# A change to a kernel

A Trainium2 kernel in Tile. Each change is traced through the code before it is run; then its result is given, and at the end why.

## The inputs

From the reference program:

~~~python
D_MODEL = 1024
BATCH = 1
SEQ = 512
DEPTH = 1
HEAD_DIM = 64
ROPE_THETA = 500000.0
ROT_DIM = HEAD_DIM // 4
Q_BLOCK = 128
NEG_INF = -1e30
DIFF_HEADS = 4
DIFF_QK_DIM = HEAD_DIM
DIFF_V_DIM = 2 * HEAD_DIM
MLA_HEADS = 8
MLA_Q_RANK = 384
MLA_KV_RANK = 256
MLA_NOPE_DIM = 64
MLA_ROPE_DIM = 32
MLA_V_DIM = 64
DIL_PATTERNS = ((128, 1), (512, 4), (2048, 16))
DIL_GROUPS = len(DIL_PATTERNS)
DIL_HEADS = 4
DIL_QK_DIM = HEAD_DIM
DIL_V_DIM = 2 * HEAD_DIM
BRANCH_A = DIFF_HEADS * DIFF_V_DIM
BRANCH_B = MLA_HEADS * MLA_V_DIM
BRANCH_C = DIL_HEADS * DIL_V_DIM
N_BRANCHES = 3
IN_SIZES = (DIFF_HEADS * 2 * DIFF_QK_DIM, DIFF_HEADS * 2 * DIFF_QK_DIM, DIFF_HEADS * DIFF_V_DIM,
            MLA_Q_RANK, MLA_KV_RANK, MLA_ROPE_DIM,
            DIL_GROUPS * DIL_HEADS * DIL_QK_DIM, DIL_GROUPS * DIL_HEADS * DIL_QK_DIM,
            DIL_GROUPS * DIL_HEADS * DIL_V_DIM,
            N_BRANCHES * D_MODEL)
IN_WIDTH = int(sum(IN_SIZES))
N_EXPERTS = 16
TOP_K = 2
~~~

The reference program's inputs, by name, type and shape:

~~~text
x: float32 [1, 512, 1024]
positions: int32 [1, 512]
ln_in_g: float32 [1024]
ln_in_b: float32 [1024]
w_in: float32 [1, 1024, 8352]
b_gate: float32 [1, 3072]
lam_q1: float32 [1, 64]
lam_k1: float32 [1, 64]
lam_q2: float32 [1, 64]
lam_k2: float32 [1, 64]
diff_norm_g: float32 [1, 128]
mla_q_norm_g: float32 [1, 384]
mla_kv_norm_g: float32 [1, 256]
w_mla_qb: float32 [1, 384, 768]
w_mla_kvb: float32 [1, 256, 1024]
w_branch_a: float32 [1, 512, 1024]
w_branch_b: float32 [1, 512, 1024]
w_branch_c: float32 [1, 512, 1024]
w_out: float32 [1, 1024, 1024]
ln1_g: float32 [1, 1024]
ln1_b: float32 [1, 1024]
router_w: float32 [1024, 16]
router_bias: float32 [16]
w_exp_gate: float32 [1, 16, 1024, 256]
w_exp_up: float32 [1, 16, 1024, 256]
w_exp_down: float32 [1, 16, 256, 1024]
w_sh_gate: float32 [1, 1024, 256]
w_sh_up: float32 [1, 1024, 256]
w_sh_down: float32 [1, 256, 1024]
ln2_g: float32 [1, 1024]
ln2_b: float32 [1, 1024]
~~~

## The kernel

This version passes the check below. Parts that the changes do not touch are left out, as marked.

~~~python
import math
from contextlib import ExitStack
import concourse.bass as bass
import concourse.tile as tile
from concourse import mybir
from concourse._compat import with_exitstack
import concourse._compat as _compat
def _warn_once_fixed(msg, *args, **kwargs):
    pass
_compat.warn_once_per_call_stack = _warn_once_fixed
_compat.log.warn_once_per_call_stack = _warn_once_fixed
try:
    import concourse.bass as _b
    _b.log.warn_once_per_call_stack = _warn_once_fixed
except Exception:
    pass
F32 = mybir.dt.float32
FR = mybir.dt.float32r
BF = mybir.dt.bfloat16
I32 = mybir.dt.int32
AF = mybir.ActivationFunctionType
OP = mybir.AluOpType
AX = mybir.AxisListType
PSUM = bass.MemoryType.PSUM
DRAM = bass.MemoryType.DRAM
D = 1024
S = 512
NT = 4
KB = 8
NE = 16
NL = 2
CAP = 128
ALPHA = 2.0 ** 0.25
LAM_INIT = 0.8 - 0.6 * math.exp(-0.0)
WCH = 2048
NEG = -1e30
THETA = 500000.0
PLAN = "P0 P1 S0 A0 P2 S2 A1 P3 P4 S3 A2 P5 S5 A3 L0 L1 L2 N T Q0 H0 H1 Q1 H2 H3 Q2 H4 H5 Q3 H6 H7 P6 P7 S6 P8 S7 P9 C0 P10 S9 P11 S10 P12 C1 P13 S12 P14 S13 P15 C2 P16 S15 P17 S16 C3"
ORDER = ("u0 m u1 P20 P21 P30 a0 A0 P22 g0 P31 a1 A1 P23 g1 P32 T0 a2 A2 P33 b g2 a3 T1 A3 R0 M0 g3 R1 c T2 s0 N0 R2 f0 s1 T3 M1 R3 r N1 M2 f1 "
         "h0 N2 k o0 M3 i0 f2 h1 o1 N3 i1 S10 X f3 h2 S11 h3")
AFTER = {0: "o2 i2", 2: "D0", 4: "D1", 6: "D2", 8: "D3"}
class Recorder:
    def __init__(self, engine, ops):
        self.engine, self.ops = engine, ops
    def __getattr__(self, name):
        return lambda *a, **k: self.ops.append(lambda: getattr(self.engine, name)(*a, **k))
class Body:
    def __init__(self, ctx, tc, a, stop=None, dbg=None, cap=CAP):
        self.ctx, self.tc, self.nc, self.a = ctx, tc, tc.nc, a
        self.stop, self.dbg, self.cap = stop, dbg or {}, cap
        self.alt = 0
    def dump(self, name, ap):
        if name in self.dbg:
            self.nc.sync.dma_start(self.dbg[name], ap)
    def recip_sqrt(self, pool, v, eps, n):
        steps = self.recip_sqrt_steps(pool, v, eps, n)
        while True:
            try:
                next(steps)
            except StopIteration as r:
                return r.value
    def recip_sqrt_steps(self, pool, v, eps, n):
        nc = self.nc
        ve = pool.tile([128, n], F32, name="rs_v", bufs=4)
        y = pool.tile([128, n], F32, name="rs_y", bufs=4)
        t = pool.tile([128, n], F32, name="rs_t", bufs=4)
# ... lines 67 to 77 left out
        return y
    def mm3(self, out, lh, ll, rh, rl, start, stop):
        nc = self.nc
        nc.tensor.matmul(out, lh, rh, start=start, stop=False)
        nc.tensor.matmul(out, lh, rl, start=False, stop=False)
        nc.tensor.matmul(out, ll, rh, start=False, stop=stop)
    def slot_tile(self, kind):
        n = self.wn[kind]
        self.wn[kind] = (n + 1) % sum(b[kind] for _, *b in self.wps)
        for pool, *b in self.wps:
            if n < b[kind]:
                return pool.tile([128, self.wlen], FR if kind in (1, 2) else F32, name=f"w{kind}", bufs=b[kind])
            n -= b[kind]
    def wpools(self, wlen, *pools):
        self.wlen, self.wps, self.wn = wlen, list(pools), [0, 0, 0, 0]
    def wstart(self, src, n, kind=0):
        raw = self.slot_tile(kind)
        self.nc.sync.dma_start(raw[:, :n], src)
        return raw
    def wsplit(self, raw, n, steps=1, eng=None):
        hi, lo = self.slot_tile(1), self.slot_tile(2)
        for i in range(0, n, n // steps):
            cs = slice(i, i + n // steps)
            self.split(hi[:, cs], lo[:, cs], raw[:, cs], eng)
        return hi, lo
    def wload(self, src, n):
        return self.wsplit(self.wstart(src, n), n)
    def split(self, hi, lo, src, eng=None):
        nc = self.nc
        nc.scalar.activation(hi, src, AF.Copy)
        (eng or nc.vector).tensor_sub(lo, src, hi.bitcast(F32))
    def evac(self, out, src):
        self.alt ^= 1
        if self.alt:
            self.nc.scalar.activation(out, src, AF.Copy)
        else:
            self.nc.vector.tensor_copy(out, src)
    def mm_bank(self):
        return self.ps.tile([128, 512], F32, name="mm", bufs=2)
    def tr_bank(self):
        return self.ps.tile([128, 512], F32, name="tr", bufs=2)
    def sc_bank(self):
        return self.ps.tile([128, 512], F32, name="sc", bufs=2)
    def pv_bank(self):
        return self.ps.tile([128, 512], F32, name="pv", bufs=1)
    def consts(self):
        nc, tc, ctx = self.nc, self.tc, self.ctx
        cp = self.cp = ctx.enter_context(tc.tile_pool(name="consts", bufs=1))
        self.wctx = ExitStack()
        self.wp = self.wctx.enter_context(tc.tile_pool(name="w", bufs=2))
        self.wpools(1024, (self.wp, 2, 3, 3, 0))
        self.ps = ctx.enter_context(tc.tile_pool(name="psum", bufs=1, space=PSUM))
        self.dp = ctx.enter_context(tc.tile_pool(name="dram", bufs=1, space=DRAM))
        self.pos = cp.tile([128, NT], I32, name="pos")
        nc.gpsimd.dma_start(self.pos, self.a["positions"])
        self.inv = cp.tile([128, 24], F32, name="inv")
        nc.gpsimd.dma_start(self.inv, self.a["inv_freq"].to_broadcast([128, 24]))
        self.jp = cp.tile([128, 128], I32, name="jp")
        nc.gpsimd.iota(self.jp, pattern=[[1, 128]], base=0, channel_multiplier=-1)
        self.idf = cp.tile([128, 128], F32, name="idf")
        nc.vector.tensor_scalar(self.idf, self.jp, 0.0, None, op0=OP.is_equal)
        self.idr = cp.tile([128, 128], FR, name="idr")
        nc.vector.tensor_scalar(self.idr, self.jp, 0.0, None, op0=OP.is_equal)
    def rope_tables(self):
        nc, cp = self.nc, self.cp
        W = 24
        posf = cp.tile([128, NT], F32, name="posf")
# ... lines 145 to 147 left out
        for n in ("ang", "k", "kh", "kl", "t", "u", "cos", "sin"):
            f[n] = (cp if n in ("cos", "sin") else self.t0).tile([128, NT, W], F32, name="rp_" + n)
        v = nc.vector
        sh = [128, NT, W]
        v.tensor_tensor(f["ang"], posf[:, :, None].to_broadcast(sh), inv[:, None, :].to_broadcast(sh), op=OP.mult)
        def rnd(out, src, scale):
            v.tensor_scalar(out, src, scale, None, op0=OP.mult)
            v.tensor_scalar(out, out, 12582912.0, None, op0=OP.add)
            v.tensor_scalar(out, out, -12582912.0, None, op0=OP.add)
# ... lines 157 to 172 left out
        PI = 3.1415925
# ... lines 174 to 180 left out
    def masks(self):
        nc, cp = self.nc, self.cp
        dm = self.jp
        mk = cp.tile([128, 9, 128], BF, name="mk")
        ta = self.t0.tile([128, 128], F32, name="mk_a")
        tb = self.t0.tile([128, 128], F32, name="mk_b")
        def band(out, lo, hi):
            nc.vector.tensor_scalar(ta, dm, float(lo), None, op0=OP.is_lt)
            nc.vector.tensor_scalar(tb, dm, float(hi), None, op0=OP.is_gt)
            nc.vector.tensor_add(ta, ta, tb)
            nc.vector.tensor_scalar(out, ta, NEG, None, op0=OP.mult)
# ... lines 192 to 199 left out
        ki = self.t0.tile([128, 128], I32, name="mk_i")
# ... lines 201 to 203 left out
    def vectors(self):
        nc, cp, a = self.nc, self.cp, self.a
        def cols(name, n):
            t = cp.tile([128, n], F32, name="v_" + name)
            nc.gpsimd.dma_start(t, a[name])
            return t
# ... lines 210 to 215 left out
        lam = self.t0.tile([128, 4, 64], F32, name="lam")
        nc.gpsimd.dma_start(lam, a["lam"].to_broadcast([128, 256]))
        pr = self.t0.tile([128, 2, 64], F32, name="lam_p")
        nc.vector.tensor_mul(pr, lam[:, 0:4:2, :], lam[:, 1:4:2, :])
        sm = cp.tile([128, 2], F32, name="lam_s")
        nc.vector.reduce_sum(sm, pr, axis=AX.X)
        nc.scalar.activation(sm, sm, AF.Exp)
        self.nlam = cp.tile([128, 1], F32, name="nlam")
        nc.vector.tensor_sub(self.nlam, sm[:, 1:2], sm[:, 0:1])
        nc.vector.tensor_scalar(self.nlam, self.nlam, -LAM_INIT, None, op0=OP.add)
        self.ones = cp.tile([128, 128], F32, name="ones")
        nc.vector.memset(self.ones, 1.0 / 128)
        self.eps6 = cp.tile([128, 1], F32, name="eps6")
        nc.vector.memset(self.eps6, 1e-6)
    def ln_norm(self, pool, x, gb):
        nc = self.nc
        st = pool.tile([128, 2, 6], F32, name="ln_st", bufs=2)
        for i in range(2):
            nc.vector.bn_stats(st[:, i, :], x[:, i * 512:(i + 1) * 512])
        mv = pool.tile([128, 2], F32, name="ln_mv", bufs=2)
        nc.vector.bn_aggr(mv, st)
        rs = self.recip_sqrt(pool, mv[:, 1:2], 1e-5, 1)
        nm = pool.tile([128, 1], F32, name="ln_nm", bufs=2)
        nc.vector.scalar_tensor_tensor(nm, mv[:, 0:1], -1.0, rs, op0=OP.mult, op1=OP.mult)
        nc.scalar.activation(x, x, AF.Identity, scale=rs, bias=nm)
        nc.vector.tensor_mul(x, x, gb[:, 0])
        nc.gpsimd.tensor_add(x, x, gb[:, 1])
    def to_T(self, x, c, hi, lo):
        nc = self.nc
        for g in range(2):
            p = self.tr_bank()
            for k in range(4):
                kb = 4 * g + k
                nc.tensor.transpose(p[:, k * 128:(k + 1) * 128], x[:, kb * 128:(kb + 1) * 128], self.idf)
            sl = slice(c * 128, (c + 1) * 128)
            pv = p.rearrange("p (a b) -> p a b", a=4)
            self.split(hi[:, 4 * g:4 * g + 4, sl], lo[:, 4 * g:4 * g + 4, sl], pv)
    def ln_in(self):
        nc, tc, a = self.nc, self.tc, self.a
        self.xctx = ExitStack()
        xp = self.xctx.enter_context(tc.tile_pool(name="xnT", bufs=1, side="right", reuse_waits="tile"))
        self.xh = xp.tile([128, KB, S], FR, name="xh")
        self.xl = xp.tile([128, KB, S], FR, name="xl")
        self.octx = ExitStack()
        self.op = self.octx.enter_context(tc.tile_pool(name="outs", bufs=1, side="right", reuse_waits="tile"))
        self.xn_dram = self.dp.tile([NT, 128, D], F32, name="xn_dram")
        with tc.tile_pool(name="ln0", bufs=1) as lp:
            xs = []
            xin = a["x"].rearrange("(i c) d -> c i d", c=NT)
            for c in range(NT):
                xt = lp.tile([128, D], F32, name="x_in", bufs=NT)
                nc.sync.dma_start(xt, xin[c])
                xs.append(xt)
            gb = lp.tile([128, 2, D], F32, name="gb")
            nc.sync.dma_start(gb, a["ln_in"].to_broadcast([128, 2 * D]))
            for c in range(NT):
                x = xs[c]
# ... lines 273 to 275 left out
    def proj(self, src, ncols, use):
        n = 4 * ncols
        W = [[t[:, :n].rearrange("p (k n) -> p k n", k=4) for t in self.wload(src[:, i * n:(i + 1) * n], n)]
             for i in range(2)]
        for c2 in range(2):
            p = self.mm_bank().rearrange("p (c n) -> p c n", c=2)
            for l in range(2):
                c = 2 * c2 + l
                for kb in range(KB):
                    sl = slice(c * 128, (c + 1) * 128)
                    self.mm3(p[:, l, :ncols], self.xh[:, kb, sl], self.xl[:, kb, sl], W[kb // 4][0][:, kb % 4, :],
                             W[kb // 4][1][:, kb % 4, :], kb == 0, kb == KB - 1)
            use(c2, p[:, :, :ncols])
    def rope(self, q, nh, off, half, coff):
        g = self.nc.gpsimd
        sh = [128, NT, nh, half]
        cs = self.cos[:, :, None, coff:coff + half].to_broadcast(sh)
        sn = self.sin[:, :, None, coff:coff + half].to_broadcast(sh)
        x1 = q[:, :, :, off:off + half]
        x2 = q[:, :, :, off + half:off + 2 * half]
        t = [self.qp.tile([128, 128], F32, name=f"rt{i}", bufs=1)[:, :NT * nh * half]
             .rearrange("p (c h d) -> p c h d", c=NT, h=nh) for i in range(4)]
        g.tensor_tensor(t[0], x1, cs, op=OP.mult)
        g.tensor_tensor(t[1], x2, sn, op=OP.mult)
        g.tensor_tensor(t[2], x2, cs, op=OP.mult)
        g.tensor_tensor(t[3], x1, sn, op=OP.mult)
        g.tensor_tensor(x1, t[0], t[1], op=OP.subtract)
        g.tensor_tensor(x2, t[2], t[3], op=OP.add)
    def qf(self):
        return self.qp.tile([128, NT, 256], F32, name="qf", bufs=3)
    def T(self):
        return self.ap.tile([128, S], FR, name="T", bufs=16)
    def V(self):
        return self.ap.tile([128, 2, NT, 128], FR, name="V", bufs=4)
    def E(self):
        return self.ap.tile([128, 768], F32, name="e", bufs=4)
    def small(self, n, name):
        return self.ap.tile([128, n], F32, name=name, bufs=6)
    def stack_T(self, u, kind):
        nc = self.nc
        hl = self.ap.tile([128, NT, 3, 64], FR, name="hl", bufs=2)
# ... lines 317 to 334 left out
        def use(c2, p):
            if n_u:
                self.evac(qf[:, 2 * c2:2 * c2 + 2, :w], p[:, :, :w])
            for i, V in enumerate(v_tiles):
                sl = slice(w + 128 * i, w + 128 * (i + 1))
                self.split(V[:, 0, 2 * c2:2 * c2 + 2, :], V[:, 1, 2 * c2:2 * c2 + 2, :], p[:, :, sl])
# ... lines 341 to 345 left out
    def stacks(self, qf, kinds):
        return [self.stack_T(qf[:, :, u, :], k) for u, k in enumerate(kinds)]
    def softmax_exp(self, src, out, nmax, scale, rsum):
        nc = self.nc
        sm = self.small(1, "sm")
        nc.scalar.activation(out, src, AF.Exp, bias=nmax, scale=scale, accum_out=sm)
        nc.vector.reciprocal(rsum, sm)
    def pt_tiles(self):
        return (self.ap.tile([128, 1536], FR, name="pth", bufs=2), self.ap.tile([128, 1536], FR, name="ptl", bufs=2))
    def p_T(self, e, l, pth, ptl):
        nc = self.nc
        p = self.tr_bank()
        for kb in range(NT):
            nc.tensor.transpose(p[:, kb * 128:(kb + 1) * 128], e[:, kb * 128:(kb + 1) * 128], self.idf)
        hv = pth[:, :1024].rearrange("p (k n) -> p k n", k=NT)[:, :, l * 128:(l + 1) * 128]
        lv = ptl[:, :1024].rearrange("p (k n) -> p k n", k=NT)[:, :, l * 128:(l + 1) * 128]
        self.split(hv, lv, p.rearrange("p (k n) -> p k n", k=NT))
# ... lines 363 to 389 left out
    def kinds(self, n):
        return ("qqqk", "kk", "")[n % 3] if n >= 6 else "" if n % 3 == 1 else "qqkk"
# ... lines 392 to 394 left out
        for half in range(2):
# ... lines 396 to 428 left out
        nc.scalar.activation(sq, ms, AF.Ln, bias=self.eps6)
        nc.scalar.activation(sq, sq, AF.Exp, scale=-0.5)
        nc.vector.scalar_tensor_tensor(o, o, self.dng, sq, op0=OP.mult, op1=OP.mult)
        nc.gpsimd.dma_start(self.out_dram[h], o)
    def latent_proj(self, i):
        if i == 0:
            t = self.cq = self.qf()
        elif i == 1:
            t = self.cq2 = self.qf()[:, :, :128]
            self.kr = self.ap.tile([128, NT, 32], F32, name="kr", bufs=1)
        else:
            t = self.ckv = self.qf()
        def use(c2, p):
            cs = slice(2 * c2, 2 * c2 + 2)
            self.evac(t[:, cs], p[:, :, :t.shape[2]])
            if i == 1:
                self.evac(self.kr[:, cs], p[:, :, 128:160])
# ... lines 446 to 448 left out
    def latent_norm(self):
        nc = self.nc
        ss = self.ap.tile([128, 3, NT], F32, name="b_ss", bufs=1)
# ... lines 452 to 457 left out
        rs = self.recip_sqrt(self.ap, ss[:, 0:2].rearrange("p a b -> p (a b)"), 1e-6, 2 * NT)
# ... lines 459 to 474 left out
    def b_proj(self, pr):
# ... lines 476 to 482 left out
        V = self.V()
# ... lines 484 to 503 left out
        scale = 96 ** -0.5
# ... lines 505 to 514 left out
        for half in range(2):
# ... lines 516 to 540 left out
    def attn_c(self, h, q, k, Vs):
        nc = self.nc
        pv = self.pv_bank()
        for half in range(2):
# ... lines 545 to 587 left out
        if h == 3:
            t = self.ap.tile([128, 1536], FR, name="pth", bufs=2)
# ... lines 590 to 595 left out
    def attention(self):
        tc = self.tc
        self.out_dram = self.dp.tile([12, 128, S], F32, name="out_dram")
        self.g_dram = self.dp.tile([3, 8, 2, 128, S], F32, name="g_dram")
        with tc.tile_pool(name="attn", bufs=1, reuse_waits="tile") as self.ap, \
                tc.tile_pool(name="qf", bufs=1, reuse_waits="tile") as self.qp:
# ... lines 602 to 610 left out
    def side_weights(self, src):
        raw = self.wp.tile([128, 1024], F32, name="graw", bufs=1)
        self.nc.sync.dma_start(raw, src)
        hi, lo = [self.wp.tile([128, 1024], FR, name=n, bufs=1) for n in ("ghi", "glo")]
        self.split(hi, lo, raw)
        return hi, lo
    def gm_bank(self):
        return self.ps.tile([128, 512], F32, name="gm", bufs=1)
    def gate(self, e, j):
        nc = self.nc
        n = 8 * e + j
        hi, lo = [t.rearrange("p (k n) -> p k n", k=KB) for t in self.side_weights(self.a["w_gate"][n])]
        p = self.gm_bank()
        for kb in range(KB):
            self.mm3(p, hi[:, kb], lo[:, kb], self.xh[:, kb], self.xl[:, kb], kb == 0, kb == KB - 1)
        t = self.ap.tile([128, S], F32, name="gt", bufs=2)
        nc.scalar.activation(t, p, AF.Tanh, scale=0.5, bias=self.hbg[:, n:n + 1])
        return t
    def store_gates(self, e):
        for j in range(8):
            self.nc.gpsimd.dma_start(self.g_dram[e, j, 0], self.gate(e, j))
    def branch_out(self, e, k):
        raw = self.ap.tile([128, S], F32, name="gt", bufs=2)
        self.nc.sync.dma_start(raw, self.out_dram[4 * e + k])
        hi, lo = [self.op.tile([128, S], FR, name=n, bufs=4) for n in ("och", "ocl")]
        self.split(hi, lo, raw)
        return hi, lo
    def branch_mm(self, p, j, w, outs, ks):
        cs = slice(j % 2 * 128, (j % 2 + 1) * 128)
        w = [t[:, :1024].rearrange("p (k n) -> p k n", k=4) for t in w]
        for k in ks:
            self.mm3(p, w[0][:, k, cs], w[1][:, k, cs], *outs[k], k == 0, k == 3)
    def gated(self, p, t, u=None):
        self.nc.vector.scalar_tensor_tensor(t, t, 1.0, p, op0=OP.add, op1=OP.mult)
        if u is not None:
            self.nc.gpsimd.tensor_add(t, t, u)
    def store_branch(self, e):
        nc = self.nc
        outs = [self.branch_out(e, k) for k in range(4)]
        for j in range(8):
            if j % 2 == 0:
                w = self.side_weights(self.a["w_br"][e, j // 2])
            t = self.ap.tile([128, S], F32, name="gt", bufs=2)
            nc.sync.dma_start(t, self.g_dram[e, j, 0])
            u = None
            if e:
                u = self.ap.tile([128, S], F32, name="gt", bufs=2)
# ... lines 658 to 662 left out
    def last_branch(self):
# ... lines 664 to 668 left out
        def begin(j):
# ... lines 670 to 675 left out
            else:
                g[j] = [self.ap.tile([128, S], F32, name="gt", bufs=2) for _ in range(2)]
# ... lines 678 to 693 left out
    def mix(self):
        nc, tc, a = self.nc, self.tc, self.a
        def pool(name, ctx=self.ctx, **kw):
            return ctx.enter_context(tc.tile_pool(name=name, bufs=1, reuse_waits="tile", **kw))
        self.lnp = pool("ln")
        self.xp = pool("xT")
        xp = pool("x1")
        self.x1 = [xp.tile([128, D], F32, name=f"x1{c}") for c in range(NT)]
        self.wp = pool("w2")
        self.wpools(WCH, (self.wp, 3, 4, 4, 1))
        self.yp = pool("ys")
# ... lines 705 to 707 left out
        self.gb1 = pool("gb1", gctx).tile([128, 2, D], F32, name="gb1")
# ... lines 709 to 714 left out
        W = {}
        self.st = [self.lnp.tile([128, 4, 6], F32, name=f"st{c}") for c in range(NT)]
        def wout(q):
            W[q] = [t.rearrange("p (k n) -> p k n", k=KB) for t in self.wsplit(raw[q], WCH, 1 if q else 4)]
        def part(q, c):
            p = self.mm_bank()
            sl = slice(c * 128, (c + 1) * 128)
            for kb in range(KB):
                self.mm3(p[:, :256], self.xh[:, kb, sl], self.xl[:, kb, sl], W[q][0][:, kb], W[q][1][:, kb], kb == 0,
                         kb == KB - 1)
            xs = self.x1[c][:, q * 256:(q + 1) * 256]
            nc.vector.scalar_tensor_tensor(xs, xs, ALPHA, p[:, :256], op0=OP.mult, op1=OP.add)
            nc.vector.bn_stats(self.st[c][:, q], xs)
# ... lines 728 to 736 left out
        self.rest = lambda: self.region(part, gctx, pool)
    def region(self, part, gctx, pool):
        nc, a = self.nc, self.a
        shw, xT, ps, hs, hT, oh, ix = [], {}, {}, {}, {}, {}, {}
# ... lines 741 to 744 left out
        def token(t, n):
# ... lines 746 to 788 left out
                def use(half, y):
                    xs = x[:, half * 512:(half + 1) * 512]
                    nc.vector.scalar_tensor_tensor(xs, xs, ALPHA, y, op0=OP.mult, op1=OP.add)
# ... lines 792 to 806 left out
            elif t == "X":
                self.exT = {0: self.x_T(self.xg.pop(0))}
            elif t == "S":
                self.esplit(n // 10, n % 10)
# ... lines 811 to 814 left out
    def run(self, order):
        for s in order.split():
            self.token(s[0], int(s[1:] or 0))
    def token(self, t, n):
        self.region_step(t, n)
    def estart(self, e, ks):
        self.eraw.setdefault(e, {}).update({k: self.wstart(self.a["w_exp"][e, k], WCH, k // 2 * 3) for k in ks})
    def esplit(self, e, k, eng=None):
        self.eW.setdefault(e, {})[k] = self.wsplit(self.eraw[e][k], WCH, eng=eng)
    def moe_loads(self):
        nc, a, rp = self.nc, self.a, self.lnp
        self.rw = rp.tile([128, KB, 16], F32, name="rw")
        nc.gpsimd.dma_start(self.rw, a["router_w"])
        self.rb = rp.tile([128, NE], F32, name="rb")
        nc.gpsimd.dma_start(self.rb, a["router_bias"].to_broadcast([128, NE]))
    def moe_consts(self):
        nc, rw, rp = self.nc, self.rw, self.lnp
        self.rhl = rp.tile([128, KB, 32], FR, name="rhl")
        nc.vector.tensor_copy(self.rhl[:, :, 0:16], rw)
        nc.vector.tensor_sub(self.rhl[:, :, 16:32], rw, self.rhl[:, :, 0:16].bitcast(F32))
        self.lg = rp.tile([128, NT, NE], F32, name="lg")
        it = self.xp.tile([128, 256], F32, name="h", bufs=2)[:, :128].bitcast(I32)
        nc.gpsimd.iota(it, pattern=[[1, 128]], base=1, channel_multiplier=0)
        self.itf = rp.tile([128, 128], F32, name="itf")
        nc.gpsimd.tensor_copy(self.itf, it)
        self.Lm = rp.tile([128, 128], BF, name="Lm")
        nc.vector.tensor_scalar(self.Lm, self.jp, 0.0, None, op0=OP.is_gt)
        self.on = rp.tile([128, 128], BF, name="on")
        nc.vector.memset(self.on, 1.0)
        self.pw = rp.tile([128, NE], F32, name="pw")
        nc.vector.tensor_scalar(self.pw, self.itf[:, :NE], -1.0, NE + 1.0, op0=OP.mult, op1=OP.add)
        self.eb = rp.tile([128, NE], F32, name="eb")
        nc.vector.tensor_scalar(self.eb, self.itf[:, :NE], float(CAP), -float(CAP), op0=OP.mult, op1=OP.add)
        self.tk = rp.tile([128, NT, 2], BF, name="tk")
        pi = rp.tile([128, 1], I32, name="pi")
# ... lines 850 to 853 left out
        self.x1_dram = self.dp.tile([S, D], F32, name="x1_dram")
        self.ys_dram = self.dp.tile([(NE - NL) * CAP, D], F32, name="ys_dram")
    def ln1_norm(self, c):
        nc, x = self.nc, self.x1[c]
        mv = self.lnp.tile([128, 2], F32, name="ln_mv", bufs=2)
        nc.vector.bn_aggr(mv, self.st[c])
        rs = self.recip_sqrt(self.lnp, mv[:, 1:2], 1e-5, 1)
        nm = self.lnp.tile([128, 1], F32, name="ln_nm", bufs=2)
        nc.vector.scalar_tensor_tensor(nm, mv[:, 0:1], -1.0, rs, op0=OP.mult, op1=OP.mult)
        self.rs1[c] = rs, nm
    def ln1_apply(self, c):
        nc, x = self.nc, self.x1[c]
        rs, nm = self.rs1[c]
        for i in range(2):
            cs = slice(i * 512, (i + 1) * 512)
            nc.scalar.activation(x[:, cs], x[:, cs], AF.Identity, scale=rs, bias=nm)
    def ln1_scale(self, c):
        nc, x, gb = self.nc, self.x1[c], self.gb1
        for i in range(2):
            cs = slice(i * 512, (i + 1) * 512)
            nc.vector.tensor_mul(x[:, cs], x[:, cs], gb[:, 0, cs])
            (nc.vector if c == NT - 1 else nc.gpsimd).tensor_add(x[:, cs], x[:, cs], gb[:, 1, cs])
    def ln1_logits(self, c, xh, xl):
        nc = self.nc
        p = self.pv_bank()
        for kb in range(KB):
            nc.tensor.matmul(p[:, :32], xh[:, kb], self.rhl[:, kb], start=(kb == 0), stop=False)
            nc.tensor.matmul(p[:, :16], xl[:, kb], self.rhl[:, kb, 0:16], start=False, stop=(kb == KB - 1))
        t = self.lnp.tile([128, NE], F32, name="lgt", bufs=2)
        nc.vector.tensor_copy(t, p[:, 16:32])
        nc.vector.tensor_add(self.lg[:, c], p[:, 0:16], t)
    def route(self, tiles):
        nc, v = self.nc, self.nc.vector
        n = len(tiles)
        ts = slice(tiles[0], tiles[0] + n)
        new = self.lnp.tile
        def R(*sh):
            self.cnt = getattr(self, "cnt", 0) + 1
            return new([128, *sh], F32, name=f"r{self.cnt}")
        if tiles[0] == 0:
            for k in ("rs", "o1", "o2", "sel"):
                setattr(self, k, new([128, NT, NE], BF if k == "sel" else F32, name="r_" + k))
        s, o1, o2 = [t[:, ts] for t in (self.rs, self.o1, self.o2)]
        b = R(n, NE)
        nc.scalar.activation(s, self.lg[:, ts], AF.Exp, scale=-1.0)
        v.tensor_scalar(s, s, 1.0, None, op0=OP.add)
        v.reciprocal(s, s)
        v.tensor_add(b, s, self.rb[:, None, :].to_broadcast([128, n, NE]))
        g = b.rearrange("p c (g k) -> p (c g) k", k=4)
        P = R(4 * n, 6)
# ... lines 904 to 907 left out
        v.reduce_max(gs.rearrange("p c g -> p (c g)"), P, axis=AX.X)
        def first_max(o, src, m, op=OP.is_equal, scale=None):
            sh = list(src.shape)
            w = self.pw[:, None, :sh[2]].to_broadcast(sh)
            mx = R(n)
            if n == 1:
                v.reduce_max(mx, src, axis=AX.X)
                v.scalar_tensor_tensor(o[:, 0], src[:, 0], mx, self.pw[:, :sh[2]], op0=OP.is_equal, op1=OP.mult)
                v.reduce_max(mx, o, axis=AX.X)
                v.tensor_scalar(o[:, 0], o[:, 0], mx, scale, op0=op, op1=OP.mult if scale else OP.bypass)
                return
            v.reduce_max(mx, src, axis=AX.X)
            v.tensor_tensor(o, src, mx[:, :, None].to_broadcast(sh), op=OP.is_equal)
            v.tensor_tensor(o, o, w, op=OP.mult)
            v.reduce_max(mx, o, axis=AX.X)
            v.tensor_tensor(o, o, mx[:, :, None].to_broadcast(sh), op=op)
            if scale:
                v.tensor_scalar(o, o, scale, None, op0=OP.mult)
        first_max(pen, gs, None, OP.not_equal, -1e30)
        v.tensor_tensor(g, g, pen.rearrange("p c g -> p (c g)")[:, :, None].to_broadcast([128, 4 * n, 4]), op=OP.add)
        first_max(o1, b, None)
        v.scalar_tensor_tensor(b, o1, -3e30, b, op0=OP.mult, op1=OP.add)
        first_max(o2, b, None)
        v.tensor_add(self.sel[:, ts], o1, o2)
    def route_ranks(self):
        nc, v, sel = self.nc, self.nc.vector, self.sel
        p = self.pv_bank()
        for c in range(NT):
            o = p[:, c * NE:(c + 1) * NE]
            for k in range(c):
                nc.tensor.matmul(o, self.on, sel[:, k], start=(k == 0), stop=False)
            nc.tensor.matmul(o, self.Lm, sel[:, c], start=(c == 0), stop=True)
        for k in range(NT):
            nc.tensor.matmul(p[:, 64:64 + NE], self.on, sel[:, k], start=(k == 0), stop=(k == NT - 1))
        self.rkm = self.lnp.tile([128, NT, NE], F32, name="r_rkm")
        v.scalar_tensor_tensor(self.rkm.rearrange("p a b -> p (a b)"), p[:, :64], 1.0,
                               sel.rearrange("p a b -> p (a b)"), op0=OP.add, op1=OP.mult)
        self.rk = self.lnp.tile([128, 5, NE], F32, name="r_rk")
        nc.scalar.activation(self.rk.rearrange("p a b -> p (a b)"), p[:, :80], AF.Copy)
    def route_late(self):
        self.late = []
        v, g = [Recorder(e, self.late) for e in (self.nc.vector, self.nc.gpsimd)]
        rk, s, o1, o2 = self.rk[:, :NT], self.rs, self.o1, self.o2
        def R(*sh, dt=F32):
            self.cnt += 1
            return self.lnp.tile([128, *sh], dt, name=f"r{self.cnt}")
# ... lines 954 to 956 left out
        v.tensor_copy(far, ok)
        v.memset(far[:, :, NE - NL:], 0.0)
        v.tensor_add(se, rk, self.eb[:, None, :].to_broadcast([128, NT, NE]))
        v.tensor_mul(se, se, far)
        w = [R(NT), R(NT)]
        self.slot = []
# ... lines 963 to 973 left out
        self.w = []
        self.wlast = R(NL, NT)
        for k, o in enumerate((o1, o2)):
            v.tensor_mul(w[k], w[k], tot)
            l = self.wlast if k == 0 else R(NL, NT)
            lt = l.rearrange("p e c -> p c e")
            v.tensor_mul(lt, o[:, :, NE - NL:], ok[:, :, NE - NL:])
            v.tensor_tensor(lt, lt, w[k][:, :, None].to_broadcast([128, NT, NL]), op=OP.mult)
            if k:
                v.tensor_add(self.wlast, self.wlast, l)
            v.tensor_mul(u, o, far)
            f = R(NT)
# ... lines 986 to 991 left out
        for k, o in enumerate((o1, o2)):
            v.tensor_mul(u, o, ok)
            v.tensor_tensor(u, u, w[k][:, :, None].to_broadcast([128, NT, NE]), op=OP.mult)
            if k == 0:
                v.tensor_copy(ov, u)
            else:
                v.tensor_add(ov, ov, u)
        self.over_dram = self.dp.tile([NE, 128, NT], F32, name="over_dram")
# ... lines 1000 to 1003 left out
    def tick(self, n=1):
        for op in self.late[:n]:
            op()
        self.late = self.late[n:]
    def gather_oh(self, e):
        oh = self.ep.tile([128, NT, 128], BF, name="ohx", bufs=2)
        self.nc.vector.tensor_tensor(oh, self.itf[:, None, :].to_broadcast([128, NT, 128]),
                                     self.rkm[:, :, e, None].to_broadcast([128, NT, 128]), op=OP.is_equal)
        return oh
    def gather_ix(self, oh):
        p = self.pv_bank()
        for c in range(NT):
            self.nc.tensor.matmul(p[:, :2], oh[:, c], self.tk[:, c], start=(c == 0), stop=(c == NT - 1))
        return p
    def gather_rows(self, p):
        nc = self.nc
        f = self.ep.tile([128, 1], F32, name="ixf", bufs=3)
        nc.vector.reduce_sum(f, p[:, :2], axis=AX.X)
        ix = self.ep.tile([128, 1], I32, name="ix", bufs=3)
        nc.vector.tensor_copy(ix, f)
        xg = self.ep.tile([128, D], F32, name="xg", bufs=3)
        nc.gpsimd.indirect_dma_start(out=xg, out_offset=None, in_=self.x1_dram,
                                     in_offset=bass.IndirectOffsetOnAxis(ap=ix[:, :1], axis=0))
        return xg
    def x_T(self, x, pool=None):
        xh, xl = [(pool or self.xp).tile([128, KB, 128], FR, name=n, bufs=1 if pool else 2) for n in ("xgh", "xgl")]
        self.to_T(x, 0, xh, xl)
        return xh, xl
    def ffn_in(self, xh, xl, W, p=None, kbs=range(KB)):
        p = self.mm_bank() if p is None else p
        for kb in kbs:
            w = [t.rearrange("p (k n) -> p k n", k=4) for t in W[kb // 4]]
            self.mm3(p, xh[:, kb], xl[:, kb], w[0][:, kb % 4], w[1][:, kb % 4], kb == 0, kb == KB - 1)
        return p
    def ffn_act(self, p):
        nc = self.nc
        h = self.xp.tile([128, 256], F32, name="h", bufs=2)
        nc.scalar.activation(h, p[:, :256], AF.Silu)
        nc.vector.tensor_mul(h, h, p[:, 256:])
        return h
    def ffn_hT(self, h):
        nc = self.nc
        t = self.tr_bank()
        for k in range(2):
            nc.tensor.transpose(t[:, k * 128:(k + 1) * 128], h[:, k * 128:(k + 1) * 128], self.idf)
        hT = self.xp.tile([128, 2, 128], F32, name="hT", bufs=6)
        nc.scalar.activation(hT, t[:, :256].rearrange("p (a b) -> p a b", a=2), AF.Copy)
        return hT
    def ffn_out(self, hT, w, use):
        w = w.rearrange("p (k n) -> p k n", k=2)
        for half in range(2):
            y = self.sc_bank()
            cs = slice(half * 512, (half + 1) * 512)
            for k in range(2):
                self.nc.tensor.matmul(y, hT[:, k], w[:, k, cs], start=k == 0, stop=k == 1)
            use(half, y)
    def ffn(self, xh, xl, W, use):
        self.ffn_out(self.ffn_hT(self.ffn_act(self.ffn_in(xh, xl, W))), W[2], use)
    def ffn_weights(self, src):
        return [self.wload(src[i], WCH) for i in range(2)] + [self.wstart(src[2], WCH, 3)]
    def overflow(self):
        nc, a = self.nc, self.a
        with self.tc.For_i(0, NE, 1) as e:
            g = self.ep.tile([128, NT], F32, name="over_g", bufs=1)
            nc.sync.dma_start(g, self.over_dram[bass.ds(e, 1)].rearrange("e p c -> p (e c)"))
            W = self.ffn_weights([a["w_exp"][bass.ds(e, 1), i].rearrange("e p n -> p (e n)") for i in range(3)])
            for c in range(NT):
                x = self.ep.tile([128, D], F32, name="xg", bufs=3)
                nc.sync.dma_start(x, self.x1_dram[c * 128:(c + 1) * 128])
                xh, xl = self.x_T(x)
                def use(half, y):
                    xs = self.x1[c][:, half * 512:(half + 1) * 512]
                    nc.vector.scalar_tensor_tensor(xs, y, g[:, c:c + 1], xs, op0=OP.mult, op1=OP.add)
                self.ffn(xh, xl, W, use)
    def experts(self):
        nc = self.nc
        xg, W, split = self.xg, self.eW, self.esplit
        xT, hT = self.exT, {}
        self.yl, self.ohT = {}, {}
        def out(e):
            if e >= NE - NL:
                t = self.slot_tile(2)
                self.yl[e] = (t[:, :D], t[:, D:])
                def use(half, y):
                    cs = slice(half * 512, (half + 1) * 512)
                    self.split(self.yl[e][0][:, cs], self.yl[e][1][:, cs], y)
            else:
                ys = self.yp.tile([128, D], F32, name="ys", bufs=2)
                def use(half, y):
                    nc.scalar.activation(ys[:, half * 512:(half + 1) * 512], y, AF.Copy)
            self.ffn_out(hT.pop(e), self.eraw[e][2], use)
            if e < NE - NL:
                nc.gpsimd.dma_start(self.ys_dram[e * CAP:(e + 1) * CAP], ys)
        self.route_late()
        for e in range(NE):
            nxt = e + 1 if e + 1 < NE else None
            oh = None
            if e + 3 < NE:
                self.estart(e + 3, range(3))
            p = self.ffn_in(*xT.pop(e), W[e])
            if nxt and e:
                for k in range(2):
                    split(nxt, k)
                    self.tick()
            if e + 3 < NE:
                oh = self.gather_oh(e + 3)
                self.tick()
            self.run(AFTER.get(e, ""))
            late = e + 3 - NL if NE <= e + 3 < NE + NL else None
            if late is not None:
                oh = self.last_oh(late)
            h = self.ffn_act(p)
            self.tick()
            if nxt:
                xT[nxt] = self.x_T(xg.pop(nxt))
            if e:
                out(e - 1)
            if nxt is None:
                rows = self.back()
            hT[e] = self.ffn_hT(h)
            self.tick()
            if late is not None:
                self.last_T(late, oh)
            elif oh is not None:
                oh = self.gather_ix(oh)
            if oh is not None and late is None:
                xg[e + 3] = self.gather_rows(oh)
            if e == 10:
                self.tick(99)
        self.combine(rows, range(2))
        out(NE - 1)
        self.combine(rows, range(2, NT))
        self.yt = {(0, half): self.to_tokens(0, half) for half in range(2)}
    def back(self):
        rows = []
        for c in range(NT):
            ys = self.slot_tile(0 if c < 3 else 1).bitcast(F32).rearrange("p (k n) -> p k n", k=2)
            for k in range(2):
                self.nc.gpsimd.indirect_dma_start(
                    out=ys[:, k], out_offset=None, in_=self.ys_dram,
                    in_offset=bass.IndirectOffsetOnAxis(ap=self.slot[k][:, c:c + 1], axis=0))
            rows.append(ys)
        return rows
    def combine(self, rows, tiles):
        nc = self.nc
        for c in tiles:
            x = self.x1[c]
            for k in range(2):
                y, w = rows[c][:, k], self.w[k][:, c:c + 1]
                if c == NT - 1:
                    nc.scalar.activation(y, y, AF.Copy, scale=w)
                    nc.gpsimd.tensor_add(x, x, y)
                else:
                    nc.vector.scalar_tensor_tensor(x, y, w, x, op0=OP.mult, op1=OP.add)
    def last_oh(self, e):
        nc = self.nc
        w = self.yp.tile([128, NT, 128], F32, name="ohw", bufs=1)
        for c in range(NT):
            nc.vector.tensor_scalar(w[:, c], self.itf, self.rkm[:, c, e, None], self.wlast[:, e - NE + NL, c, None],
                                    op0=OP.is_equal, op1=OP.mult)
        return w
    def last_T(self, e, w):
        p = self.pv_bank()
        for c in range(NT):
            self.nc.tensor.transpose(p[:, c * 128:(c + 1) * 128], w[:, c], self.idf)
        if not self.ohT:
            self.ohs = self.slot_tile(0).bitcast(FR).rearrange("p (e k n) -> p e k n", e=NL, k=2)
        self.ohT[e] = [self.ohs[:, e - NE + NL, k] for k in range(2)]
        self.split(*self.ohT[e], p)
    def to_tokens(self, c, half):
        y = (self.mm_bank() if half else self.sc_bank()) if c else self.pv_bank() if half else self.gm_bank()
        ts, cs = slice(c * 128, (c + 1) * 128), slice(half * 512, (half + 1) * 512)
        for e in range(NE - NL, NE):
            oh, ys = self.ohT[e], self.yl[e]
            self.mm3(y, oh[0][:, ts], oh[1][:, ts], ys[0][:, cs], ys[1][:, cs], e == NE - NL, e == NE - 1)
        return y
    def ln2(self, gb):
        nc = self.nc
        out = self.a["out"].rearrange("(i c) d -> c i d", c=NT)
        chain, scale = {}, {}
        for c in range(NT + 1):
            small, big = chain.get(c - 1, iter(())), scale.get(c - 2, iter(()))
            if c < NT:
                st = self.lnp.tile([128, 2, 6], F32, name="ln_st", bufs=2)
                x = self.x1[c]
                chain[c] = self.ln_chain(x, st)
                scale[c] = self.ln_scale(x, gb, out[c], c == NT - 1)
            for half in range(2):
                if c < NT:
                    cs = slice(half * 512, (half + 1) * 512)
                    y = self.yt.pop((c, half), None)
                    nc.vector.tensor_add(x[:, cs], x[:, cs], self.to_tokens(c, half) if y is None else y)
                    self.step(small, 2)
                    nc.vector.bn_stats(st[:, half, :], x[:, cs])
                    self.step(big, 1)
                    self.step(small, 2)
                else:
                    self.step(small, 2)
                    self.step(big, 1)
            self.step(small, 99)
            self.step(big, 99)
        self.step(scale[NT - 1], 99)
    def step(self, ops, n):
        for _ in range(n):
            next(ops, None)
    def ln_chain(self, x, st):
        nc = self.nc
        mv = self.lnp.tile([128, 2], F32, name="ln_mv", bufs=2)
        nc.vector.bn_aggr(mv, st)
        yield
        rs = yield from self.recip_sqrt_steps(self.lnp, mv[:, 1:2], 1e-5, 1)
        nm = self.lnp.tile([128, 1], F32, name="ln_nm", bufs=2)
        nc.vector.scalar_tensor_tensor(nm, mv[:, 0:1], -1.0, rs, op0=OP.mult, op1=OP.mult)
        for i in range(2):
            cs = slice(i * 512, (i + 1) * 512)
            nc.scalar.activation(x[:, cs], x[:, cs], AF.Identity, scale=rs, bias=nm)
    def ln_scale(self, x, gb, out, last):
        nc = self.nc
        for i in range(2):
            cs = slice(i * 512, (i + 1) * 512)
            nc.vector.tensor_mul(x[:, cs], x[:, cs], gb[:, 0, cs])
            (nc.vector if last else nc.gpsimd).tensor_add(x[:, cs], x[:, cs], gb[:, 1, cs])
            if last:
                nc.sync.dma_start(out[:, cs], x[:, cs])
            if i == 0:
                yield
        if not last:
            nc.sync.dma_start(out, x)
    def moe(self):
        nc, tc, a = self.nc, self.tc, self.a
        with tc.manual_schedule():
            self.rest()
            self.experts()
        gb2 = self.slot_tile(1).bitcast(F32).rearrange("p (k n) -> p k n", k=2)
        nc.sync.dma_start(gb2, a["ln2"].to_broadcast([128, 2 * D]))
        most = nc.values_load(self.most[0:1, 0:1], min_val=0, max_val=S,
                              skip_runtime_bounds_check_because="a count of tokens")
# ... lines 1241 to 1245 left out
def hybrid_encoder_kernel(ctx: ExitStack, tc: tile.TileContext, a, stop=None, dbg=None, cap=CAP):
    b = Body(ctx, tc, a, stop, dbg, cap)
    b.consts()
    with tc.tile_pool(name="t0", bufs=1) as b.t0:
        b.ln_in()
        b.vectors()
        b.rope_tables()
        b.masks()
    b.attention()
    b.mix()
    b.moe()
# ... lines 1257 to 1266 left out
    def blk(*parts):
        b = np.concatenate([w[:, :, o:o + n] for o, n in parts], axis=2)
        return b.transpose(1, 0, 2).reshape(128, -1)
# ... lines 1270 to 1300 left out
    def gated(g, u, d):
        n = g.shape[0]
        gu = np.concatenate([g, u], axis=2).reshape(n, 2, 4, 128, 512).transpose(0, 1, 3, 2, 4).reshape(n, 2, 128, WCH)
        d = d.reshape(n, 1, 2, 128, D).transpose(0, 1, 3, 2, 4).reshape(n, 1, 128, WCH)
        return np.concatenate([gu, d], axis=1)
# ... lines 1306 to 1308 left out
def kernel(**inputs):
    import numpy as np
    import concourse.bacc as bacc
    from concourse.bass_utils import run_bass_kernel_spmd
    nc = bacc.Bacc("TRN2", target_bir_lowering=False, num_devices=1)
    arrays, aps = {}, {}
    for name, v in layout(inputs).items():
        arrays[f"in_{name}"] = v
        aps[name] = nc.dram_tensor(f"in_{name}", v.shape, mybir.dt.from_np(v.dtype), kind="ExternalInput").ap()
    aps["out"] = nc.dram_tensor("out_0", (S, D), F32, kind="ExternalOutput").ap()
    with tile.TileContext(nc, schedule_with_timeline_sim=True) as tc:
        hybrid_encoder_kernel(tc, aps)
    r = run_bass_kernel_spmd(nc, [arrays], core_ids=[0])
    return np.asarray(r.results[0]["out_0"]).reshape(1, S, D)
~~~

## The check

Each version is built for the chip and then run in the instruction-level simulator with its race detector on. The run must end, and the outputs must be finite and agree with the reference within bounds. A version can fail by a data race, a semaphore race, a deadlock, NaN or inf, wrong values, a read of memory that it has not written, or a refusal by the build. The simulator fills memory that was never written with NaN and refuses most reads of bytes that still belong to an earlier tile. Tile gives a tile its slot at its first write; tiles of one tag take their slots in the order in which the code first writes them, while other ready work may be reordered; a deadlock over slots is found when the kernel is built. The race detector takes semaphore waits and drains, with what follows from them, as order. Queue order serves between TensorE's matmuls and transposes, except in the row-tile case below; on another engine it does not order a compute instruction's write after an earlier compute instruction's read, whatever the distance. It also counts as data races, when nothing orders them, two engines on one PSUM bank and 32-partition quadrant, reads included; two matmuls from different row tiles of one tiling mode into one bank and quadrant; and two Pool instructions in which different Q7 cores both read or both write the same 16 partitions, the cores being counted from each operand's start partition. A wait on an engine's compute instruction covers its earlier compute instructions. Most reads of SBUF or PSUM bytes last written under another tensor's name are refused, padding included.

## Change 1, to the kernel above

~~~diff
--- before.py
+++ after.py
@@ -28,7 +28,7 @@
 NT = 4
 KB = 8
 NE = 16
-NL = 2
+NL = 3
 CAP = 128
 ALPHA = 2.0 ** 0.25
 LAM_INIT = 0.8 - 0.6 * math.exp(-0.0)
@@ -1079,14 +1079,17 @@
         nc = self.nc
         xg, W, split = self.xg, self.eW, self.esplit
         xT, hT = self.exT, {}
-        self.yl, self.ohT = {}, {}
+        self.yl, self.ohT, self.wsl, self.yt = {}, {}, {}, {}
         def out(e):
             if e >= NE - NL:
-                t = self.slot_tile(2)
-                self.yl[e] = (t[:, :D], t[:, D:])
+                t = self.slot_tile(1 if e == NE - 1 else 2)
+                hi, lo = self.yl[e] = (t[:, :D], t[:, D:])
+                w = self.wsl[e]
                 def use(half, y):
                     cs = slice(half * 512, (half + 1) * 512)
-                    self.split(self.yl[e][0][:, cs], self.yl[e][1][:, cs], y)
+                    nc.scalar.activation(hi[:, cs], y, AF.Copy, scale=w)
+                    nc.vector.scalar_tensor_tensor(lo[:, cs], y, w, hi[:, cs].bitcast(F32), op0=OP.mult,
+                                                   op1=OP.subtract)
             else:
                 ys = self.yp.tile([128, D], F32, name="ys", bufs=2)
                 def use(half, y):
@@ -1100,6 +1103,8 @@
             oh = None
             if e + 3 < NE:
                 self.estart(e + 3, range(3))
+            if e == NE - 2:
+                rows = self.back()
             p = self.ffn_in(*xT.pop(e), W[e])
             if nxt and e:
                 for k in range(2):
@@ -1112,14 +1117,16 @@
             late = e + 3 - NL if NE <= e + 3 < NE + NL else None
             if late is not None:
                 oh = self.last_oh(late)
+            if nxt is None:
+                self.combine(rows, range(2))
             h = self.ffn_act(p)
             self.tick()
+            if nxt is None:
+                self.combine(rows, range(2, 3))
             if nxt:
                 xT[nxt] = self.x_T(xg.pop(nxt))
             if e:
                 out(e - 1)
-            if nxt is None:
-                rows = self.back()
             hT[e] = self.ffn_hT(h)
             self.tick()
             if late is not None:
@@ -1130,14 +1137,16 @@
                 xg[e + 3] = self.gather_rows(oh)
             if e == 10:
                 self.tick(99)
-        self.combine(rows, range(2))
+        for half in range(2):
+            self.to_tokens(0, half, range(NE - NL, NE - 1))
         out(NE - 1)
-        self.combine(rows, range(2, NT))
-        self.yt = {(0, half): self.to_tokens(0, half) for half in range(2)}
+        self.combine(rows, range(3, NT))
+        for half in range(2):
+            self.to_tokens(0, half, range(NE - 1, NE))
     def back(self):
         rows = []
         for c in range(NT):
-            ys = self.slot_tile(0 if c < 3 else 1).bitcast(F32).rearrange("p (k n) -> p k n", k=2)
+            ys = self.slot_tile(3 if c == 1 else 0).rearrange("p (k n) -> p k n", k=2)
             for k in range(2):
                 self.nc.gpsimd.indirect_dma_start(
                     out=ys[:, k], out_offset=None, in_=self.ys_dram,
@@ -1156,26 +1165,34 @@
                 else:
                     nc.vector.scalar_tensor_tensor(x, y, w, x, op0=OP.mult, op1=OP.add)
     def last_oh(self, e):
-        nc = self.nc
-        w = self.yp.tile([128, NT, 128], F32, name="ohw", bufs=1)
+        oh = self.yp.tile([128, NT, 128], F32, name="ohw", bufs=1)
+        self.nc.vector.tensor_tensor(oh, self.itf[:, None, :].to_broadcast([128, NT, 128]),
+                                     self.rkm[:, :, e, None].to_broadcast([128, NT, 128]), op=OP.is_equal)
+        return oh
+    def last_T(self, e, oh):
+        nc = self.nc
+        p, q = self.pv_bank(), self.gm_bank()
         for c in range(NT):
-            nc.vector.tensor_scalar(w[:, c], self.itf, self.rkm[:, c, e, None], self.wlast[:, e - NE + NL, c, None],
-                                    op0=OP.is_equal, op1=OP.mult)
-        return w
-    def last_T(self, e, w):
-        p = self.pv_bank()
+            nc.tensor.transpose(p[:, c * 128:(c + 1) * 128], oh[:, c], self.idf)
         for c in range(NT):
-            self.nc.tensor.transpose(p[:, c * 128:(c + 1) * 128], w[:, c], self.idf)
+            nc.tensor.matmul(q[:, :1], oh[:, c], self.wlast[:, e - NE + NL, c, None], start=c == 0, stop=c == NT - 1)
         if not self.ohT:
-            self.ohs = self.slot_tile(0).bitcast(FR).rearrange("p (e k n) -> p e k n", e=NL, k=2)
-        self.ohT[e] = [self.ohs[:, e - NE + NL, k] for k in range(2)]
-        self.split(*self.ohT[e], p)
-    def to_tokens(self, c, half):
-        y = (self.mm_bank() if half else self.sc_bank()) if c else self.pv_bank() if half else self.gm_bank()
+            self.ohs = self.slot_tile(0).bitcast(FR).rearrange("p (e n) -> p e n", e=4)
+        self.ohT[e] = self.ohs[:, e - NE + NL]
+        nc.scalar.activation(self.ohT[e], p, AF.Copy)
+        self.wsl[e] = self.lnp.tile([128, 1], F32, name="wsl", bufs=NL)
+        nc.vector.tensor_copy(self.wsl[e], q[:, :1])
+    def to_tokens(self, c, half, experts):
+        y = self.yt.get((c, half))
+        if y is None:
+            bank = (self.gm_bank, self.pv_bank, self.mm_bank, self.mm_bank, self.sc_bank, self.sc_bank, self.tr_bank,
+                    self.tr_bank)[2 * c + half]
+            y = self.yt[c, half] = bank()
         ts, cs = slice(c * 128, (c + 1) * 128), slice(half * 512, (half + 1) * 512)
-        for e in range(NE - NL, NE):
-            oh, ys = self.ohT[e], self.yl[e]
-            self.mm3(y, oh[0][:, ts], oh[1][:, ts], ys[0][:, cs], ys[1][:, cs], e == NE - NL, e == NE - 1)
+        for e in experts:
+            for part in self.yl[e]:
+                self.nc.tensor.matmul(y, self.ohT[e][:, ts], part[:, cs], start=e == NE - NL and part is self.yl[e][0],
+                                      stop=False)
         return y
     def ln2(self, gb):
         nc = self.nc
@@ -1186,15 +1203,17 @@
             if c < NT:
                 st = self.lnp.tile([128, 2, 6], F32, name="ln_st", bufs=2)
                 x = self.x1[c]
-                chain[c] = self.ln_chain(x, st)
+                chain[c] = self.ln_chain(c, st)
                 scale[c] = self.ln_scale(x, gb, out[c], c == NT - 1)
             for half in range(2):
                 if c < NT:
                     cs = slice(half * 512, (half + 1) * 512)
-                    y = self.yt.pop((c, half), None)
-                    nc.vector.tensor_add(x[:, cs], x[:, cs], self.to_tokens(c, half) if y is None else y)
+                    y = self.yt.get((c, half))
+                    if y is None:
+                        y = self.to_tokens(c, half, range(NE - NL, NE))
+                    nc.tensor.matmul(y, self.idf, x[:, cs], start=False, stop=True)
                     self.step(small, 2)
-                    nc.vector.bn_stats(st[:, half, :], x[:, cs])
+                    nc.vector.bn_stats(st[:, half, :], y)
                     self.step(big, 1)
                     self.step(small, 2)
                 else:
@@ -1206,8 +1225,8 @@
     def step(self, ops, n):
         for _ in range(n):
             next(ops, None)
-    def ln_chain(self, x, st):
-        nc = self.nc
+    def ln_chain(self, c, st):
+        nc, x = self.nc, self.x1[c]
         mv = self.lnp.tile([128, 2], F32, name="ln_mv", bufs=2)
         nc.vector.bn_aggr(mv, st)
         yield
@@ -1216,7 +1235,7 @@
         nc.vector.scalar_tensor_tensor(nm, mv[:, 0:1], -1.0, rs, op0=OP.mult, op1=OP.mult)
         for i in range(2):
             cs = slice(i * 512, (i + 1) * 512)
-            nc.scalar.activation(x[:, cs], x[:, cs], AF.Identity, scale=rs, bias=nm)
+            nc.scalar.activation(x[:, cs], self.yt[c, i], AF.Identity, scale=rs, bias=nm)
     def ln_scale(self, x, gb, out, last):
         nc = self.nc
         for i in range(2):
~~~

### Trace

**Step 1. The hunks.**
- `NL` 2→3: sizes of `ys_dram`, `wlast`; the zeroed part of `far`; `late`.
- `out(e)`: the `yl` slot is tag `w1` for e=15, else `w2`; y is scaled by `wsl[e]` on ACT and DVE.
- `back()` moves to the top of e=14.
- `combine` of tiles 0, 1, 2 moves into e=15.
- Tail: `to_tokens(0, half)` split around `out(15)`; `combine` of tile 3.
- `back()` slots: `w3` for c=1, else `w0`.
- `last_oh`, `last_T`: plain one-hot, a new matmul into `gm`, new tag `wsl`, `ohs` as 4×512.
- `to_tokens`: eight banks, two matmuls per expert, `stop=False`.
- `ln2`, `ln_chain`: identity matmul of x into y; y read from PSUM.

`region`, parts of `route_late` and the end of `moe` are left out and are not guessed at.

**Step 2. When `late` fires.** `late = e + 3 - NL` equals e, under `16 <= e+3 < 19`: e = 13, 14, 15. `last_T(e)` ends iteration e, and `out(e)` runs in iteration e+1 or the tail, so `wsl[e]` and `ohT[e]` are written before their readers. `wsl` has `bufs=NL`, three tiles for three slots. `wlast` is written by recorded ops, which have run by `tick(99)` at e=10 at the latest.

**Step 3. Does `back()` read finished rows?** `ys_dram` holds 13×128 rows. `out(e-1)` at e=13 stores expert 12, the last with `e < NE - NL`. `back()` at e=14 follows. `far[:, :, 13:]` is zeroed, so `se` is 0 for experts 13 to 15, row 0, written by `out(0)`. The largest printed index is expert 12: 1536+127 < 1664.

**Step 4. Tag `w0`, 3 slots on the printed call** (`wpools(WCH, (self.wp, 3, 4, 4, 1))`). `estart` uses kind `k // 2 * 3`: k=0,1 go to `w0`, k=2 to `w3`. The last `estart` is at e=12, for expert 15. Its raws are read by `split(15, k)` at e=14. Later first writes, in code order:
- e=13, `last_T`: `ohs`. Raws of 14 were split earlier in e=13, so the live tiles are raw(15,0), raw(15,1), `ohs`: 3.
- e=14, `back()`: c=0, c=2, c=3, three more `w0` tiles.

`ohs` is last read in `ln2`'s `to_tokens`. c=0 and c=2 can take the two raw slots once `split(15, k)` has run. On three slots c=3 then needs the slot of c=0, c=2 or `ohs`. On three slots the earliest release is c=0, after `combine(rows, range(2))` on DVE in e=15. The passing code placed `ohs` at e=14 and three rows at e=15, also four tiles, with row c=2, on three slots, waiting on `combine` of row 0. What is new is how early the waiting gathers are issued.

**Step 5. Does that wait close a cycle?** The gathers sit on the Pool queue. Behind them in e=14 and e=15 the printed code issues no Pool work: `esplit` is called with `eng=None`, so DVE; `gather_rows` ended at e=12; `out(13)` and `out(14)` have no DMA; `AFTER` has no key above 8. The next Pool op is `tensor_add` in `combine` of tile 3, which needs row 3 anyway. `split(15, k)` is written after `back()` but runs on ACT and DVE and needs raw(15) plus free `w1`/`w2` slots, not the rows. `combine` of tile 0 needs only row 0. On three slots the `w0` chain resolves: row 0 → combine 0 → row 3.

**Step 6. Tag `w3`, 1 slot on the printed call.** One tile per expert, `eraw[e][2]`, read by `ffn_out` in `out(e)`. With one slot, the load for expert 13 waits for `out(12)`, 14 waits for `out(13)`, 15 waits for `out(14)`. This count disagrees with prefetching three experts ahead, so it is tested against the passing code. `estart(15)` at e=12 issues on the sync queue raw(15,0), raw(15,1), down(15). Earlier, down(14), issued at e=11, waits for `out(13)` at e=14. With an in-order sync queue, raw(15,k) would land only after `out(13)`, while `split(15,k)` stands before `out(13)` in e=14's code, and `out(13)` needs ACT. In strict code order the passing version would hang. So either `region` (left out in part) adds more pools, which the loop of `slot_tile` over `self.wps` supports, or ready work is reordered. The total number of `w3` slots is not settled by the printed lines.

**Step 7. The new `w3` tile, under each reading.** Row c=1 is first written after down(15) in code order.
- One slot: it needs the release of down(15), read in `out(NE - 1)` in the tail. `combine(rows, range(2))` needs row 1 and stands on DVE before `ffn_act(p)` of e=15, whose `tensor_mul` feeds `hT[15]` and so `out(15)`. If DVE keeps code order under `manual_schedule`, this is a cycle. If ready work moves, the data flow has none for `out(15)`, but row 2's gather follows on the Pool queue without harm.
- Several slots: `slot_tile` rotates over pools; row 1 takes the next position, held by the oldest down tile. With 3 slots that is down(13), released by `out(13)` in e=14, before the combine. With 2 it is down(14), released by `out(14)` in e=15, after `combine(range(2))` on DVE, while `out(14)` now needs DVE (`scalar_tensor_tensor` reading y) though only for y's banks; its matmuls read down(14), and two `sc` banks hold both halves, but they need `hT[14]` only, so PE can release it unless PE is held. With 4 or more it is free.

The same doubt corrects step 4: with extra pools the `w0` count is looser than traced.

**Step 8. Tags `w1`, `w2`, 4 slots.** `w2`: W14 (2), W15 (2), then `yl[13]` in e=14 after `ffn_in(14)` freed two, `yl[14]` in e=15. `w1`: `yl[15]` and `gb2` after `ffn_in(15)`. Both fit.

**Step 9. Operands.** The new matmul has F32 `oh` [128,128] and F32 `wlast` [128,1], output one column; `wlast` is zero-or-weight per token, so `wsl` is the weight per expert slot, 0 for empty slots. `ohT` is FR and holds 0/1 exactly; `yl` parts are FR. The DVE op takes one PSUM input, y, with an SBUF pointer scalar. The identity matmul uses F32 `idf` and F32 x, 512 columns, one bank. Whether F32 and FR matmuls may share a group, the Trainium skill does not say.

**Step 10. PSUM.** `gm`, `pv` for c=0 follow `last_T(15)`'s tiles, released by its copies. `out(15)` uses `sc`, so no `start` touches the open groups; the Trainium skill, PSUM — Partial Sum Buffer, states that a first matmul clears bits only in its own bank. `mm`, `sc`, `tr` each give two tiles for two slots. `start` is set once, at e=13, hi part. y = Σ experts + x, normalised into x after the matmul read of x, ordered by Tile. `bn_stats` and the ACT read of y are chained through `rs`. With `overflow` called in the unseen end of `moe`, `yt[0, 1]` and `yt[0, 0]` hold `pv` and `gm`, as before, and `overflow` uses `mm`, `tr`, `sc`.

**Step 11. Forecast.** Values, banks and indices close. The open item is row 1 on `w3`: on the printed count of one slot with code order kept, it deadlocks at build. Step 6 shows that those two conditions together would already hang the passing version, so at least one does not hold, and the alternatives traced in step 7 resolve. The riskiest new access is `slot_tile(3 if c == 1 else 0)`, closed by the release of an earlier down tile in `out(e - 1)`. A pass is forecast with a wide margin of doubt; deadlock ranks next, then a build refusal.

Verdict before the run: it passes the check (chance of passing: 57 in 100).

### Result

The version passed the check.

## Why change 1 passed

A near version deadlocked:

~~~text
DeadlockException: Deadlock detected!
Tile mm_10479 (needed by I-10432, BassTileConditionalBlock from kernel.py::1262) is waiting for a slot of tag 'mm' (without tag= or offset=, a tile's tag is its name) of pool 'psum' (bufs=2); only 1 of that tag's slots is held (by mm_10411), but this control-flow block can't start until as many are free as its body uses.
If the tiles on a line above must be live at the same time, raise bufs= for their tag or give some of them another tag.
  line 1340, in kernel: with tile.TileContext(nc, schedule_with_timeline_sim=True) as tc:
~~~

From that version to this one:

~~~diff
--- before.py
+++ after.py
@@ -1142,8 +1142,6 @@
         out(NE - 1)
         self.combine(rows, range(3, NT))
-        self.to_tokens(1, 0, range(NE - NL, NE - 1))
         for half in range(2):
             self.to_tokens(0, half, range(NE - 1, NE))
-        self.to_tokens(1, 0, range(NE - 1, NE))
     def back(self):
         rows = []
~~~

The tight place is PSUM held across the control-flow block at the end of `moe`. Those lines are left out; the block is likely the call of `overflow`. The rule comes from the message: the block "can't start until as many are free as its body uses". `overflow` takes `mm` in `ffn_in`, `tr` in `to_T` and `ffn_hT`, and `sc` in `ffn_out`, each with `bufs=2`. A y tile from `to_tokens` stays live until `ln_chain` reads `self.yt[c, i]`.

This version opens only `to_tokens(0, half, ...)` in `experts`. Index `2 * c + half` is 0 or 1, so `gm_bank` and `pv_bank`, which `overflow` does not use. The banks for c = 1 to 3 are taken in `ln2` under `if y is None`. The kernel before the change also opened only c = 0, on the same two banks.

The near version added `self.to_tokens(1, 0, ...)`: index 2, `mm_bank`. It is the only `mm` tile with readers after the block, so it is mm_10411, holding one of two slots until `ln2`, while mm_10479, needed by the block, waits for a slot. Without those two lines the version passes.

SBUF fits on the printed counts. The body takes two tiles each of `w0`, `w1`, `w2` and one of `w3`, where no tile is read after the block. Held are `ohs` (1 of 3), `yl[15]` and `gb2` (2 of 4), `yl[13]` and `yl[14]` (2 of 4). `yl[15]` on `w2` would leave one free (not run). The chip was not run.

The trace in hindsight. Step 10 decided it: y for c = 0 holds `gm` and `pv`, while `overflow` uses `mm`, `tr`, `sc`. It placed `overflow` in left-out lines. Step 11 ranked row 1 on `w3` as riskiest instead.

Step 4 is false in "placed `ohs` at e=14": with `NL = 2`, `late = e + 1` under `16 <= e + 3 < 18` first fires at e = 13.

Step 6 is false in "In strict code order the passing version would hang", and step 11 repeats it. `out(13)` needs ACT only to copy y out. Its matmuls, which alone read down(13), need `hT[13]` and two `sc` banks, and the ACT work of e=13 provides both, so on the printed lines they release the slot without waiting for `split(15, k)`.

Step 7's cycle, for one slot with DVE in code order, stands. The pass therefore shows that these two conditions do not both hold, but not which of the other readings does. Step 8 did not count the weight tiles of `overflow`. Step 9's doubt on F32 and FR matmuls in one group is settled for build and simulator only.

To carry over. When a change opens a tile before a control-flow block and reads it after, list the tags that the block's body takes and check that `bufs` minus the tiles held across it still covers the body. Do this for PSUM banks and SBUF tags alike.
